# A change to a kernel

A Trainium2 kernel in raw Bass. Each change is traced through the code before it is run; then its result is given, and at the end why.

## The inputs

From the reference program:

~~~python
D_MODEL = 1024
BATCH = 1
SEQ = 256
DEPTH = 1
EPS = 1e-6
CONV_WIDTH = D_MODEL
CONV_K = 3
GDN_HEADS = 8
GDN_DK = 128
GDN_DV = 128
GDN_CONV_K = 4
GDN_CHUNK = 64
GDN_QK = GDN_HEADS * GDN_DK
GDN_VW = GDN_HEADS * GDN_DV
D_FF = 256 * ((8 * D_MODEL // 3 + 255) // 256)
FFN_CONV_K = 3
IN_SPLITS = (CONV_WIDTH, CONV_WIDTH, CONV_WIDTH, GDN_QK, GDN_QK, GDN_VW, GDN_VW, GDN_HEADS, GDN_HEADS, D_MODEL, D_MODEL)
IN_WIDTH = sum(IN_SPLITS)
N_HEADS_A = 8
HEAD_DIM_A = 64
ROPE_DIM_A = HEAD_DIM_A // 4
NOPE_DIM_A = HEAD_DIM_A - ROPE_DIM_A
KV_RANK = 128
IDX_HEADS = 8
IDX_DIM = 32
IDX_ROPE_DIM = IDX_DIM // 4
TOPK_MAX = 256
N_HEADS_B = 8
HEAD_DIM_B = 64
WIDTH_A = N_HEADS_A * HEAD_DIM_A
WIDTH_B = N_HEADS_B * HEAD_DIM_B
MIX_WIDTH = WIDTH_A + WIDTH_B
Q_BLOCK = 128
ROPE_THETA = 500000.0
PEER_HEADS = 8
N_KEYS = 128
N_EXPERTS = N_KEYS * N_KEYS
PEER_KEY_DIM = 128
PEER_TOPK = 16
PEER_CHUNK = 128
IN_COLS = sum(IN_SIZES)
_drawn_inputs = setup_inputs
def setup_inputs(seed=0):
    out = dict(first_inputs(seed))
    for name, value in second_inputs(seed + 1).items():
        if name != "x":
            out[name + "_2"] = value
    return out
def setup_inputs(seed=0):
    import zlib
    import numpy as np
    out = dict(_drawn_inputs(seed))
    spreads = {}
    factors = {'gdn_norm_g': 5.913,
     'norm_ffn_g': 3.335,
     'g_mix_2': 2.732,
     'g_kv_2': 7.882,
     'g_out_a_2': 8.0,
     'g_out_b_2': 8.0,
     'g_ffn_2': 5.813}
    for name, (base, spread) in spreads.items():
        noise = np.random.default_rng([zlib.crc32(name.encode()), seed]).standard_normal(out[name].shape)
        drawn = base * np.exp(spread * noise) if base else spread * noise
        out[name] = jnp.asarray(drawn.astype(out[name].dtype))
    for name, factor in factors.items():
        out[name] = (out[name] * factor).astype(out[name].dtype)
    return out
~~~

## The kernel

This version passes the check below. Parts that the changes do not touch are left out, as marked.

~~~python
from contextlib import ExitStack
import numpy as np
import concourse.bass as bass
from concourse import mybir
F32 = mybir.dt.float32
U32 = mybir.dt.uint32
I32 = mybir.dt.int32
ALU = mybir.AluOpType
ACT = mybir.ActivationFunctionType
AX = mybir.AxisListType
P = 128
S = 256
NT = S // P
D = 1024
KT = D // P
H = 8
# ... lines 17 to 19 left out
TAKE, PK = 64, 16
# ... lines 21 to 25 left out
BANK = 512
# ... lines 27 to 30 left out
C_ID, C_ONE = 0, P
# ... lines 32 to 41 left out
def constant_table():
# ... lines 43 to 53 left out
    key = np.arange(S)[None, :]
# ... lines 55 to 80 left out
NS = 3
# ... lines 82 to 94 left out
class Chain:
# ... lines 96 to 98 left out
        ins.then_inc(self.sem, 1)
        self.n += 1
# ... lines 101 to 106 stand in the diff
def att_tick(step):
    return 30 + 5 * step
# ... lines 109 to 117 stand in the diff
    table, wide, at = {}, 4, PAIR0
    for name in names:
# ... lines 120 to 127 left out
PAIR = pair_table()
# ... lines 129 to 142 left out
        turn, before = held.get(i, (0, None))
# ... lines 144 to 147 left out
def weight_blocks(A):
    w_in = A["w_in"][0].rearrange("(k p) n -> p k n", p=P)
# ... lines 150 to 162 left out
    for half in range(2):
# ... lines 164 to 168 left out
        for half in range(2):
            src = A[w][0].rearrange("(k p) n -> p k n", p=P)[:, :, half * BANK:(half + 1) * BANK]
            add(name, src, KT, BANK, *(("wo_ready", 3 if half == 0 else 1) if name == "wo" else ("pair_ready", 2)))
    up = A["w_up"][0].rearrange("(k p) (g n) -> p k g n", p=P, g=2)
    down = A["w_down"][0].rearrange("(k p) n -> p k n", p=P)
    for m in range(UPS):
        if m in (0, UPS - 1):
            count["pair_ready"] += 1 if m else 4
        add("up", up[:, :, :, 2 * P * m:2 * P * (m + 1)], KT, 4 * P, "pair_ready", 2)
        if m % 2 == 0 and m >= 2:
            add("down", down[:, 2 * m - 4:2 * m, :], 4, D, "down_ready", 2)
    add("down", down[:, FT - 2:FT, :], 2, D, "down_ready", 0)
# ... lines 181 to 187 stand in the diff
    until("vb", w2[:, :, 1976:2488], BANK, "pair_ready", PAIR["vb0"][0] + 1)
    for name, w in (("wout", "w_out_2"), ("wpq", "w_peer_q_2")):
        for half in range(2):
# ... lines 191 to 203 stand in the diff
PIECE_DONE = [("pair_ready", PAIR[n][0] + 1) for n in ("tok1a", "tok1b", "qb1a", "qb1b", "kb1a", "kb1b")] + [
    ("piece_used", 1), ("pair_ready", PAIR["qa1"][0] + 1), ("piece_used", 2), ("pair_ready", PAIR["vb1"][0] + 1),
    ("piece_used", 3), ("wout_ready", 3), ("piece_used", 4), ("wout_ready", 4)] + [
    ("pair_ready", PAIR[f"pq1{j}"][0] + 1) for j in range(4)]
def piece_places():
    out, turns, before = [], [0, 0, 0], [None, None, None]
# ... lines 210 to 213 left out
        before[b] = j
# ... lines 215 to 217 left out
def program(nc, A, out):
    ctx = ExitStack()
    with ctx:
        def sb(name, shape, dt=F32):
            return ctx.enter_context(nc.sbuf_tensor(name, shape, dt))
        def sem(name):
            return ctx.enter_context(nc.semaphore(name))
# ... lines 225 to 228 left out
        hT = sb("hT", [P, KT, S])
        wr = [sb(f"wr{i}", [P, KT * BANK]) for i in range(NS)]
        small = sb("small", [H, 6, S])
# ... lines 232 to 240 left out
        psum = ctx.enter_context(nc.psum_tensor("psum", [P, 8 * BANK], F32))
        bank = [psum[:, i * BANK:(i + 1) * BANK] for i in range(8)]
# ... lines 243 to 245 left out
        ident = cst[:, C_ID:C_ID + P]
        ones = cst[:, C_ONE:C_ONE + P]
        def region(kb, n):
            return arena[:, kb * 256:kb * 256 + n]
# ... lines 250 to 297 left out
        ikT = region(16, S)
        iqT = region(17, 2 * P).rearrange("p (b s) -> p b s", b=2)
# ... lines 300 to 306 stand in the diff
        rtmp = region(28, 4 * 72).rearrange("p (m n) -> p m n", m=4)
        score, work, negA = region(30, S), region(31, S), region(32, S)
        piece = [region(kb0, KT * 256) for kb0 in (50, 58, 66)]
        lgs = [region(66, 4 * 2 * P).rearrange("p (r u s) -> p r u s", r=4, u=2),
               region(66, 2 * 2 * S).rearrange("p (r u s) -> p r u s", r=2, u=2)]
# ... lines 312 to 318 stand in the diff
        iws = sb("iws", [P, NT, H])
        top8 = sb("top8", [P, 8])
# ... lines 321 to 345 left out
        w_in = [sem(f"w_in{i}") for i in range(NS)]
        g_in = [sem(f"g_in{i}") for i in range(SLOTS + sum(JOIN.values()))]
        p_in = [sem(f"p_in{i}") for i in range(3)]
# ... lines 349 to 355 stand in the diff
        ab = wr[6 % NS][:, 0:KT * (32 + H)].rearrange("p (k n) -> p k n", k=KT)
        pieces = [A[f"piece{j}"] for j in range(len(PIECE_FROM))]
        wpq0 = next(i for i, b in enumerate(blocks) if b[0] == "wpq")
        gring = [wr[(wpq0 + i // 2 - 1) % NS][:, (i % 2) * 2 * D:(i % 2 + 1) * 2 * D] for i in range(SLOTS - 1)]
# ... lines 360 to 370 left out
        def emptied(eng, name):
            _, b, turn = PAIR[name]
            eng.wait_ge(bank_free[b], turn + 1)
        def empties(name):
            return bank_free[PAIR[name][1]]
        def vcol(name, i):
            c = VEC[name][0] + i
            return vec[:, c:c + 1]
        block = ctx.enter_context(nc.Block())
        @block.sync
        def _(sp):
            for t in range(NT):
                sp.dma_start(x[:, t, :], A["x"][0, t * P:(t + 1) * P, :]).then_inc(x0_in[t], 16)
            sp.dma_start(cst[:, 0:C_NEG], A["consts"][:, 0:C_NEG]).then_inc(s["const_in"], 16)
            def vector_rows(pieces, signal):
                for name, row, m, r0 in pieces:
# ... lines 387 to 393 left out
                    sp.dma_start(vrow[r:r + m, t, :], src[r0:r0 + m, :]).then_inc(s[signal], 16)
# ... lines 395 to 397 left out
            for i, (name, src, k, cols, _, _) in enumerate(blocks):
                if i >= NS:
                    sp.wait_ge(s[blocks[i - NS][4]], blocks[i - NS][5])
                if i == 12:
                    sp.wait_ge(s["gates_done"], 1)
                    sp.dma_start(kept[:, :, :], small[:, 4:6, :]).then_inc(s["rows_out"], 16)
                    sp.wait_ge(s["rows_out"], 16)
                    sp.dma_start(region(94, 16 * S), kept.rearrange("h g s -> (h g s)").partition_broadcast(P)).then_inc(s["rows_in"], 16)
                if i == 0:
                    for j in range(KT // 2):
                        sp.dma_start(slot(0)[:, 2 * j:2 * j + 2, :], src[:, 2 * j:2 * j + 2, :]).then_inc(first_in[j], 16)
# ... lines 409 to 414 stand in the diff
                        sp.dma_start(half, src[:, :, g, :]).then_inc(w_in[i % NS], 16)
                else:
                    sp.dma_start(slot(i), src).then_inc(w_in[i % NS], 16)
                if i == 1:
                    vector_rows(VEC_PIECES[VEC_FIRST:], "vec_in")
                    for j, par in enumerate(("gdn_A_log", "gdn_dt_bias")):
                        sp.dma_start(gate_par[:, j:j + 1], A[par].rearrange("a h -> h a")).then_inc(s["vec_in"], 16)
                    sp.dma_start(gate_par[:, 3:4], A["b_forget_2"].rearrange("a h -> h a")).then_inc(s["vec_in"], 16)
                    sp.dma_start(posi[:, :], A["positions_2"][0].rearrange("(t p) -> p t", p=P),
                                 allow_slow_non_contiguous=True).then_inc(s["vec_in"], 16)
                if i == 2:
                    sp.dma_start(cst[:, C_NEG:], A["consts"][:, C_NEG:C_END]).then_inc(s["const_rest"], 16)
                    sp.dma_start(early, A["consts"][:, C_END:]).then_inc(s["const_rest"], 16)
                if name == "up":
                    ups += 1
                    for j in ADA_AT.get(ups - 2, ()):
                        if j >= 2:
                            sp.wait_ge(s["ada_used"], j - 1)
                        sp.dma_start(ada[j % 2], w_ada[:, :, j * BANK:(j + 1) * BANK]).then_inc(ada_in[j % 2], 16)
                if name == "tok":
# ... lines 435 to 441 stand in the diff
                        sp.dma_start(keys[:, n * 64:(n + 1) * 64], A[key][0]).then_inc(s["ffg_in"], 16)
                    sp.wait_ge(s["ada_used"], 12)
                    for j in range(2):
                        sp.dma_start(piece_land(j), pieces[j]).then_inc(p_in[j], 16)
                if name == "wo" and blocks[i - 1][0] == "wo":
                    sp.wait_ge(s["mix_done"], 4)
                    sp.dma_start(nfg, A["norm_final_g"].partition_broadcast(P)).then_inc(s["row_in"], 16)
            for j in range(2, len(pieces)):
                b, _, before = PIECE_PLACE[j]
                signal, count = ("pv_ready", UNITS) if before is None else PIECE_DONE[before]
                sp.wait_ge(s[signal], count)
                sp.dma_start(piece_land(j), pieces[j]).then_inc(p_in[b], 16)
            sp.wait_ge(s["eid_done"], H)
            sp.dma_start(gfin, A["g_final_2"].partition_broadcast(P)).then_inc(s["fin_row_in"], 16)
            sp.wait_ge(s["final_done"], 1)
            sp.dma_start(out[0, 0:P, :], x[:, 0, :]).then_inc(s["out_done"], 16)
            for half in range(2):
                sp.wait_ge(s["final_done"], 2 + half)
                c = slice(half * BANK, (half + 1) * BANK)
                sp.dma_start(out[0, P:S, c], x[:, 1, c]).then_inc(s["out_done"], 16)
            sp.wait_ge(s["out_done"], 48)
        @block.tensor
        def _(pe):
            pairs = [0]
            def weights(i):
                pe.wait_ge(w_in[i % NS], landed[i])
# ... lines 468 to 503 left out
                nc.tensor.matmul(bank[p % 4][:, 0:192], mod_pick, mod_sums, start=True, stop=True).then_inc(s["pair_ready"], 1)
            def modulation_rows():
                nc.tensor.transpose(bank[MOD0 % 4][:, 256:288], mod_all[0:32, 64:192], ident[0:32, 0:32]).then_inc(s["mod_turned"], 1)
# ... lines 507 to 533 left out
            nc.tensor.transpose(bank[0][:, 0:P], vrow[:, 0, :], ident).then_inc(s["vt_ready"], 1)
# ... lines 535 to 549 left out
            mm.then_inc(s["vt_ready"], 1)
            for i in range(1, 6):
# ... lines 552 to 559 stand in the diff
            for g in range(2):
                for t in range(NT):
                    mm = nc.tensor.transpose(bank[4][:, t * 16 + g * H:t * 16 + (g + 1) * H],
                                             small[:, 4 + g, t * P:(t + 1) * P], cst[0:H, C_ID:C_ID + H])
# ... lines 564 to 766 left out
            tiles_of = [slice(t * P, (t + 1) * P) for t in range(NT)]
# ... lines 768 to 783 left out
            def by_token(t, name, cols, ticks=()):
                o = claim_bank(f"{name}{t}")
                if t == 0:
                    weights(at[name])
                    for k in range(KT):
                        mm = nc.tensor.matmul(o[:, 0:2 * cols], hT[:, k, tiles_of[t]], slot(at[name])[:, k, :],
                                              start=k == 0, stop=k == KT - 1)
                else:
                    for half in range(2):
                        for k in range(KT):
                            if k % 4 == 0:
                                until(ticks[2 * half + k // 4])
                            if k == 0:
                                w = landed_piece(PIECE[name] + half)
                            mm = nc.tensor.matmul(o[:, half * cols:(half + 1) * cols], hT[:, k, tiles_of[t]], w[:, k, :],
                                                  start=k == 0, stop=k == KT - 1)
                        if half == 0:
                            mm.then_inc(s["piece_used"], 1)
                mm.then_inc(s["pair_ready"], 1)
            def token_half(half):
# ... lines 804 to 810 stand in the diff
                if t == 0:
                    weights(at[name])
                    w = slot(at[name])[:, :, half * 2 * P:(half + 1) * 2 * P]
                else:
                    w = landed_piece(PIECE[name] + half)
                for f in range(2):
                    if f:
                        until(tick)
                    for k in range(KT):
                        mm = nc.tensor.matmul(o[:, f * P:(f + 1) * P], w[:, k, f * P:(f + 1) * P], hT[:, k, tiles_of[t]],
# ... lines 821 to 831 stand in the diff
                for j, src in enumerate((tokp[:, 144:272], tokp[:, 272:400], ikrep, latn)):
                    mm = nc.tensor.transpose(o[:, j * P:(j + 1) * P], src, ident)
# ... lines 834 to 842 left out
            def queries_a(t):
                pe.wait_ge(s["rope_done"], 3 * t + 3)
                o = claim_bank(f"qr{t}")
                for f in range(4):
                    mm = nc.tensor.transpose(o[:, f * P:(f + 1) * P], qtok[:, f * P:(f + 1) * P], ident)
# ... lines 848 to 853 stand in the diff
                    nc.tensor.matmul(o[:, c], wuk[:, 2 * f:2 * f + 2, :], latT, start=True, stop=False, skip_group_check=True)
                    mm = nc.tensor.matmul(o[:, c], krp[:, :, :], ident, start=False, stop=True, skip_group_check=True)
# ... lines 856 to 858 left out
                nc.tensor.matmul(o[:, :], latT, wuv, start=True, stop=True).then_inc(s["pair_ready"], 1)
# ... lines 860 to 879 left out
            def turned(t, unit):
                pe.wait_ge(s["exp_done"], 2 * (UNITS * t + unit + 1))
# ... lines 882 to 888 left out
            def mixed(t, unit):
                br, pr = unit < 4, unit % 4
                if unit == 0:
# ... lines 892 to 894 left out
                    else:
                        for b in (2, 3):
                            pe.wait_ge(bank_free[b], max(v[2] for v in PAIR.values() if v[1] == b) + 1)
# ... lines 898 to 930 left out
            def until(tick):
                while summed[0] < min(tick - LAG, SETS):
                    n = summed[0]
                    summed[0] += 1
                    t, c = divmod(n, P)
                    slot_of, filling, _ = GATHER[n]
                    if n == P:
                        emptied(pe, "ks13a")
                        emptied(pe, "ks13b")
                    pe.wait_ge(g_in[slot_of], 16 * (filling + 1))
                    pe.wait_ge(s["diag_done"], n + 1)
                    for half in range(2):
                        mm = nc.tensor.matmul(bank[(6, 0)[t] + half][:, :], diag[:, n % DIAGS, :],
                                              gring[slot_of][:, D + half * BANK:D + (half + 1) * BANK], start=c == 0, stop=c == P - 1)
                        if n == SETS - 1 and half == 0:
                            mm.then_inc(s["half_done"], 1)
                    mm.then_inc(s["pe_used"], 1)
            for t in range(NT):
                for step in range(UPS - 3, UPS):
# ... lines 950 to 952 left out
                    for r in range(2):
# ... lines 954 to 958 left out
                        for n in range(2):
                            mm = nc.tensor.matmul(bank[4 + 2 * n + t][:, :], act_ffn[:, f, t * P:(t + 1) * P],
                                                  slot(downs_at + (step == UPS - 1))[:, row, n * BANK:(n + 1) * BANK],
                                                  start=False, stop=f == FT - 1)
# ... lines 963 to 974 stand in the diff
                index_scores(0, j)
# ... lines 976 to 1033 left out
            for h, (query, name) in enumerate((("pqz", "ksz"), ("pq00", "ks00"))):
# ... lines 1035 to 1040 left out
                emptied(pe, "key")
                emptied(pe, query)
                for half in range(2):
# ... lines 1044 to 1050 stand in the diff
            token_half(1)
# ... lines 1052 to 1057 stand in the diff
            until(9)
            index_scores(1, 0)
# ... lines 1060 to 1085 left out
            until(T_TURN)
            turn("mb1", 1, 4, 11)
            for q in range(4):
                until(T_WOUT + 3 * q)
                if q == 0:
                    emptied(pe, "mb1")
                w = landed_piece(PIECE["wout"] + q)
                for k in (4, 5, 6, 7, 0, 1, 2, 3):
                    if k == 0 and q == 0:
                        until(T_WOUT + 2)
# ... lines 1096 to 1117 left out
        def _(act):
            chain = Chain(act, s["act_chain"])
            A_ = nc.scalar.activation
            def first_stats():
                A_(stat[:, 4:5], eps[:, 0:1], ACT.Sqrt)
                for t in range(NT):
# ... lines 1124 to 1126 left out
                    A_(stat[:, 4 + t:5 + t], stat[:, t:t + 1], ACT.Sqrt, scale=1.0 / D, bias=eps[:, 0:1]).then_inc(s["rt_done" if t else "rt0_done"], 1)
            def tile_stats(t, ready, each=2):
# ... lines 1129 to 1131 left out
                A_(stat[:, 4 + t:5 + t], stat[:, t:t + 1], ACT.Sqrt, scale=1.0 / D, bias=eps[:, 0:1]).then_inc(s["rt_done"], 1)
            def norm_evac(n, scale, bias=None):
                for b in range(2):
                    act.wait_ge(s["tr_done"], 4 * n + b + 1)
                    for f in range(2):
                        k = 2 * b + f
                        src = bank[4 + b][:, f * S:(f + 1) * S]
                        if bias is None:
                            A_(hT[:, k, :], src, ACT.Copy, scale=scale(k)).then_inc(s["hTa"], 1)
                        else:
                            A_(hT[:, k, :], src, ACT.Identity, scale=scale(k), bias=bias(k)).then_inc(s["hTa"], 1)
# ... lines 1143 to 1156 left out
            act.wait_ge(s["angle_done"], 1)
            A_(trig[:, 3, :], trig[:, 0, :], ACT.Sin).then_inc(s["sin_done"], 1)
# ... lines 1159 to 1165 stand in the diff
            for n in range(2):
                for p in range(12 + 2 * n, 14 + 2 * n):
                    evac(p, zT, 2 * (p - 12), ACT.Silu)
                if n == 0:
                    act.wait_ge(s["gt_done"], 1)
                    A_(egt[:, :], Gtok[:, 1, 0:H], ACT.Exp).then_inc(s["eg_done"], 1)
# ... lines 1172 to 1177 left out
            for b in range(4):
                A_(qd[:, 2 * b:2 * b + 2, :], rows[:, 2 * b:2 * b + 2, 0, P:S], ACT.Exp).then_inc(s["qd_done"], 1)
            for b in range(4):
                act.wait_ge(s["row_done"], b + 1)
                part = DT.rearrange("p (t h) c -> p t h c", t=NT)[:, :, 2 * b:2 * b + 2, :]
                A_(part, part, ACT.Exp).then_inc(s["dexp_done"], 1)
# ... lines 1184 to 1203 left out
            for g in range(4):
                act.wait_ge(s["lq_ready"], 4 + g // 2 + 1)
                A_(Qc[high, 4 * g:4 * g + 4, :], quadrants(g)[high], ACT.Copy, scale=-1.0).then_inc(s["lq_used"], 1)
# ... lines 1207 to 1225 left out
            A_(sums[2], bank[4][:, :], ACT.Sqrt, scale=1.0 / P, bias=eps[:, 0:1]).then_inc(s["osqrt_done"], 1)
# ... lines 1227 to 1238 left out
            def turn_evac(name, t, scale, bias=None):
                act.wait_ge(s["pair_ready"], filled(name))
                for k in range(4):
                    src = bank_of(name)[:, k * P:(k + 1) * P]
                    dst = hT[:, (4 if name == f"mb{t}" else 0) + k, t * P:(t + 1) * P]
                    if bias is None:
                        ins = A_(dst, src, ACT.Copy, scale=scale(k))
                    else:
                        ins = A_(dst, src, ACT.Identity, scale=scale(k), bias=bias(k))
                    if k == 3:
                        ins.then_inc(empties(name), 1)
            def copy_bank(name, dst, cols, scale=1.0, func=ACT.Copy, first=0, free=True):
                act.wait_ge(s["pair_ready"], filled(name))
                src = bank_of(name)[:, first:first + cols]
                if len(dst.shape) == 3:
                    src = src.rearrange("p (a c) -> p a c", a=dst.shape[1])
                elif len(dst.shape) == 4:
                    src = src.rearrange("p (a b c) -> p a b c", a=dst.shape[1], b=dst.shape[2])
                ins = A_(dst, src, func, scale=scale)
                if free:
                    ins.then_inc(empties(name), 1)
# ... lines 1260 to 1263 left out
            def latent_stats(t):
# ... lines 1265 to 1267 left out
                A_(stat[:, 10 + t:11 + t], stat[:, 8 + t:9 + t], ACT.Sqrt, scale=1.0 / P, bias=eps[:, 0:1]).then_inc(s["lat_rt"], 1)
            def forget(t):
                c = slice(t * P, (t + 1) * P)
                act.wait_ge(s["fb_dve"], t + 1)
                chain(A_(small[:, 2, c], small[:, 1, c], ACT.Exp))
                chain.wait()
                A_(small[:, 1, c], small[:, 2, c], ACT.Ln, bias=1.0).then_inc(s["fb_act"], 1)
# ... lines 1275 to 1278 left out
            def copy_q(t, half):
                copy_bank(f"qb{t}{'ab'[half]}", qb[:, 2 * half:2 * half + 2, :], 2 * P, scale=0.125)
            def copy_k(t, half):
                copy_bank(f"kb{t}{'ab'[half]}", kb[:, 2 * half:2 * half + 2, t * P:(t + 1) * P], 2 * P)
            def exps(t, unit):
                br, pr = int(unit < 4), unit % 4
                emptied(act, f"lg{t}{unit}")
                for f, h in enumerate(att_heads(pr)):
# ... lines 1287 to 1289 left out
                    A_(part, part, ACT.Exp, scale=-1.0, bias=amax[:, m:m + 1], accum_out=ssum[:, c:c + 1]).then_inc(s["exp_done"], 1)
            def copy_turned(t, unit):
                ring = (4, 2)[t]
                act.wait_ge(s["pair_ready"], filled(f"pT{t}{unit}"))
                if unit >= ring:
                    act.wait_ge(s["pv_ready"], UNITS * t + unit - ring + 1)
                A_(pTs[t][:, unit % ring, :], bank_of(f"pT{t}{unit}")[:, 0:2 * (t + 1) * P], ACT.Copy).then_inc(empties(f"pT{t}{unit}"), 1)
            def branch_stats(t, br):
                c = 2 * t + 1 - br
                if t:
                    act.wait_ge(s["orow_done"], c - 1)
                else:
                    act.wait_ge(s["xn_done"], 7 + c)
                chain(A_(rls[0].rearrange("p r u s -> p (r u s)")[:, 0:BANK], xn[:, t, br * BANK:(br + 1) * BANK], ACT.Square,
                         accum_out=stat[:, 16 + c:17 + c]))
                chain.wait()
                A_(stat[:, 20 + c:21 + c], stat[:, 16 + c:17 + c], ACT.Sqrt, scale=1.0 / BANK, bias=eps[:, 0:1]).then_inc(s["oss_done"], 1)
# ... lines 1307 to 1314 left out
            def soften(head):
# ... lines 1316 to 1318 left out
                A_(mine, mine, ACT.Exp).then_inc(s["soft_done"], 1)
# ... lines 1320 to 1325 left out
            def until(tick):
                while laid[0] < min(tick - 1, SETS):
                    n = laid[0]
                    laid[0] += 1
                    if n % PK == 5 and n // PK + 1 < 2 * H:
                        soften(n // PK + 1)
                    if n == P + 40:
                        tile_stats(0, "x_final")
                    expert_gelu(n)
            tile_stats(0, "x2_done")
            tile_stats(0, "fin_done", 1)
# ... lines 1337 to 1346 stand in the diff
                copy_bank(f"sc0{'abcd'[j]}", rls[0][:, j, :, :], 2 * P, scale=IDX ** -0.5, func=ACT.Relu)
            copy_k(0, 0)
# ... lines 1349 to 1381 left out
            A_(stat[:, 4:5], amax[:, 2:3], ACT.Sqrt, scale=1.0 / D, bias=amax[:, 3:4]).then_inc(s["rt_done"], 1)
# ... lines 1383 to 1390 left out
            for j in range(1, 4):
                copy_peer(0, j)
                copy_scores(0, j)
# ... lines 1394 to 1405 stand in the diff
            def copy_relu(j):
# ... lines 1407 to 1425 left out
            for step in range(UNITS + 1):
                until(att_tick(step) + 3)
                if step == 1:
                    copy_bank("qr1", qa, BANK)
                if step >= 1:
# ... lines 1431 to 1442 stand in the diff
            copy_bank("g1a", hT[:, 0:4, P:S], BANK)
# ... lines 1444 to 1459 left out
            A_(stat[:, 5:6], amax[:, 2:3], ACT.Sqrt, scale=1.0 / D, bias=amax[:, 3:4]).then_inc(s["rt_done"], 1)
        @block.vector
        def _(dve):
# ... lines 1463 to 1537 left out
            chain(V.tensor_tensor(ang[:, :, last], ang[:, :, last], turns[:, :, first], ALU.add))
            chain.wait()
# ... lines 1540 to 1545 stand in the diff
            V.tensor_tensor(small[:, 1, :], small[:, 0, :], small[:, 2, :], ALU.min).then_inc(s["ab_dve"], 1)
            dve.wait_ge(s["ab_act"], 1)
            chain(V.scalar_tensor_tensor(out=small[:, 3, :], in0=small[:, 0, :], scalar=0.0, in1=small[:, 1, :],
# ... lines 1549 to 1644 left out
            def by_token(n):
                g = n % 4
                t, h0 = g // 2, 4 * (g % 2)
                dve.wait_ge(s["tok_ready"], n + 1)
                src = bank[4 + g][:, :].rearrange("p (h c) -> p h c", h=4)
                if n < 4:
                    scale, dst = Gtok[:, t, H + h0:H + h0 + 4], Vb[:, 4 * g:4 * g + 4, :]
                elif t == 0:
                    scale, dst = DT[:, h0:h0 + 4, P - 1], Kd[:, h0:h0 + 4, :]
                else:
                    scale, dst = kbs[:, h0:h0 + 4], Kb[:, h0:h0 + 4, :]
                V.tensor_tensor(dst, src, scale.unsqueeze(2).to_broadcast([P, 4, P]), ALU.mult).then_inc(s["tok_done"], 1)
# ... lines 1657 to 1797 left out
            def turn_evac(name, t):
                dve.wait_ge(s["pair_ready"], filled(name))
                for k in range(4, KT):
                    ins = V.tensor_scalar(hT[:, k, t * P:(t + 1) * P], bank_of(name)[:, (k - 4) * P:(k - 3) * P],
                                          modc[:, 1, k:k + 1], modc[:, 0, k:k + 1], ALU.mult, ALU.add)
                    if k == KT - 1:
                        ins.then_inc(empties(name), 1)
# ... lines 1805 to 1817 left out
            def rotate_tok(t):
                emptied(dve, ("tok0", "tok1b")[t])
                rotate(t, tokp[:, 144:432].rearrange("p (h n) -> p h n", n=IDX), H + 1, IROPE // 2, 8)
                dve.wait_ge(s["rope_done"], 3 * t + 1)
                rotate(t, tokp[:, P:P + ROPE].unsqueeze(1), 1, ROPE // 2, 0)
                dve.wait_ge(s["rope_done"], 3 * t + 2)
                chain(V.tensor_copy(krp[:, :, 0:ROPE], tokp[:, P:P + ROPE].unsqueeze(1).to_broadcast([P, 2, ROPE])))
                chain(V.tensor_copy(ikrep.rearrange("p (r n) -> p r n", r=4), tokp[:, 400:432].unsqueeze(1).to_broadcast([P, 4, IDX])))
                chain(V.tensor_scalar(iws[:, t, :], tokp[:, 432:440], H ** -0.5, None, ALU.mult))
                dve.wait_ge(s["lat_rt"], t + 1)
                chain(V.reciprocal(stat[:, 12 + t:13 + t], stat[:, 10 + t:11 + t]))
                chain.wait()
                V.tensor_scalar(latn, tokp[:, 0:P], stat[:, 12 + t:13 + t], None, ALU.mult).then_inc(s["lat_done"], 1)
# ... lines 1831 to 1833 left out
            def forget_logits(t):
                c = slice(t * P, (t + 1) * P)
                dve.wait_ge(s["pair_ready"], filled(f"fb{t}"))
                V.tensor_scalar(small[:, 0, c], bank_of(f"fb{t}")[0:H, 0:P], gate_par[:, 3:4], -1.0, ALU.add,
                                ALU.mult).then_inc(empties(f"fb{t}"), 1)
                emptied(dve, f"fb{t}")
                chain(V.tensor_scalar(small[:, 2, c], small[:, 0, c], -1.0, None, ALU.mult))
                chain.wait()
                V.tensor_tensor(small[:, 1, c], small[:, 0, c], small[:, 2, c], ALU.min).then_inc(s["fb_dve"], 1)
# ... lines 1843 to 1895 left out
            def branch_rows(t, br):
# ... lines 1897 to 1902 left out
                V.tensor_tensor(xn[:, t, br * BANK:(br + 1) * BANK].rearrange("p (h n) -> p h n", h=H),
                                bank[(4, 2)[t] + br][:, :].rearrange("p (h n) -> p h n", h=H),
                                ssum[:, 32 + b * H:32 + (b + 1) * H].unsqueeze(2).to_broadcast([P, H, 64]),
                                ALU.mult).then_inc(s["orow_done" if t else "xn_done"], 1)
            def branch_norm(t, br):
                c = 2 * t + 1 - br
                dve.wait_ge(s["oss_done"], c + 1)
                dve.wait_ge(s["orow_done"], c - 1)
# ... lines 1911 to 1926 left out
            def scaled_add(c, first, ready):
# ... lines 1928 to 1930 left out
                for n in range(2):
                    cols = slice(n * BANK, (n + 1) * BANK)
# ... lines 1933 to 1963 left out
            def route(head, step):
                t, h = divmod(head, H)
                cols = slice(h * PK, (h + 1) * PK)
# ... lines 1967 to 2009 left out
                if step == 9:
                    chain.wait()
                    chain(V.max_index(bpos[:, second], best[:, second], sums))
                    V.tensor_scalar(gsoft[:, t, cols], best[:, 0:PK], best[:, 0:1], None, ALU.subtract).then_inc(s["best_done"], 1)
# ... lines 2014 to 2037 left out
                if step == 16:
                    chain.wait()
                    V.tensor_copy(eid[:, t, cols], pick[:, 0, 0:PK]).then_inc(s["eid_done"], 1)
# ... lines 2041 to 2059 left out
            def until(tick):
                while dotted[0] < min(tick, SETS):
                    n = dotted[0]
                    dotted[0] += 1
                    t, c = divmod(n, P)
                    if n < 5:
                        for step in (range(9), (9, 10), (11, 12), (13, 14), (15, 16))[n]:
                            route(1, step)
                    if n == LAG:
                        for step in range(3):
                            softmax_sum(0, step)
                    if n >= PK + 4 and (n - 4) % PK == 0 and (n - 4) // PK + 1 < 2 * H:
                        route((n - 4) // PK + 1, STEPS - 1)
                    if n >= 4 and 2 <= (n - 4) // PK + 2 < 2 * H:
                        route((n - 4) // PK + 2, (n - 4) % PK)
                    if n % PK in (8, 9, 10) and n // PK + 1 < 2 * H:
                        softmax_sum(n // PK + 1, n % PK - 8)
                    if n == P + 36:
                        gated_add(0, "pe_used", (P, P), 3, "x_final", (6, 7))
                    if n == P + 52:
                        finish(0)
                    if c == 0:
                        dve.wait_ge(s["h2_done"], t + 1)
                    slot_of, filling, _ = GATHER[n]
                    dve.wait_ge(g_in[slot_of], 16 * (filling + 1))
                    V.tensor_tensor_reduce(gring[slot_of][:, 0:D], h2[t], gring[slot_of][:, 0:D], 1.0, 0.0, ALU.mult, ALU.add,
                                           dots[:, t, c:c + 1]).then_inc(s["dot_done"], 1)
            finish_block(0)
            turn_evac("h0b", 0)
            finish_block(1)
# ... lines 2090 to 2100 stand in the diff
            mask_scores(0)
            take_round(0)
# ... lines 2103 to 2125 left out
            scaled_add(1, 4, "wout_ready")
            first_peer_rows()
# ... lines 2128 to 2137 stand in the diff
            until(15)
            index_sum(1, 1)
# ... lines 2140 to 2150 left out
            for unit in range(UNITS):
# ... lines 2152 to 2157 left out
                if unit < 3:
                    until(att_tick(unit) + 3)
# ... lines 2160 to 2172 stand in the diff
            until(T_WOUT + 13)
            peer_rows(1)
# ... lines 2175 to 2193 left out
        def _(pool):
# ... lines 2195 to 2230 left out
            pool.dma_start(acc[0:1, :], A["b_ada_2"]).then_inc(s["acc_in"], 16)
# ... lines 2232 to 2251 left out
            for n in range(SETS):
# ... lines 2253 to 2259 left out
                elif n == 3:
                    pool.wait_ge(s["pair_ready"], filled("pq01"))
                elif n == 5:
                    pool.wait_ge(s["pair_ready"], filled("pq03"))
                elif n == SLOTS:
                    pool.wait_ge(s["h2_done"], 1)
                elif n in JOIN:
                    if JOIN[n] == 3:
                        pool.wait_ge(s["pv_ready"], 2 * UNITS)
# ... lines 2269 to 2288 left out
    both = np.concatenate([inputs["peer_u_2"][0], inputs["peer_v_2"][0]], axis=1)
# ... lines 2290 to 2299 left out
~~~

## The check

Each version is built for the chip and then run in the instruction-level simulator with its race detector on. The run must end, and the outputs must be finite and agree with the reference within bounds. A version can fail by a data race, a semaphore race, a deadlock, NaN or inf, wrong values, a read of memory that it has not written, or a refusal by the build. The simulator fills memory that was never written with NaN and refuses most reads of bytes that still belong to an earlier tile.

## Change 1, to the kernel above

~~~diff
--- before.py
+++ after.py
@@ -101,6 +101,7 @@
     def wait(self):
         self.eng.wait_ge(self.sem, self.n)
 PAIR0 = 71
+TOK = 440 + H
 UNITS = 8
 STEPS = 17
 T_TURN, T_WOUT, T_QUERY = 77, 78, 94
@@ -109,9 +110,9 @@
 def att_heads(pr):
     return (4 * (pr % 2) + pr // 2, 4 * (pr % 2) + pr // 2 + 2)
 def pair_table():
-    names = ("h0a h0b tok0 fb0 key qb0a idx0 qb0b sc0a sc0b sc0c sc0d kb0a kb0b lg00 lg01 qa0 lg02 pT00 kn0 va0 lg03 pT01 pT02 qr0 pT03 vb0 "
-             "lg04 lg05 pT04 lg06 pT05 lg07 mb0 pT06 pT07 h1a h1b ma0 tok1a g0a g0b pqz ksza kszb pq00 ks00a ks00b fb1 pq01 ks01a ks01b pq02 ks02a ks02b pq03 ks03a ks03b "
-             "tok1b qb1a idx1 qb1b sc1a sc1b kb1a kb1b sc1c sc1d qa1 kn1 va1 vb1 | "
+    names = ("h0a h0b tok0 key qb0a fb0 idx0 qb0b sc0a sc0b sc0c sc0d kb0a kb0b lg00 lg01 qa0 lg02 pT00 kn0 va0 lg03 pT01 pT02 qr0 pT03 vb0 "
+             "lg04 lg05 pT04 lg06 pT05 lg07 mb0 pT06 pT07 h1a h1b ma0 tok1a g0a g0b pqz ksza kszb pq00 ks00a ks00b pq01 ks01a ks01b pq02 ks02a ks02b pq03 ks03a ks03b "
+             "tok1b qb1a fb1 idx1 qb1b sc1a sc1b kb1a kb1b sc1c sc1d qa1 kn1 va1 vb1 | "
              "lg10 lg11 qr1 pT10 lg12 pT11 lg13 pT12 lg14 pT13 lg15 pT14 lg16 pT15 lg17 pT16 pT17 mb1 ma1 g1a g1b "
              "pq10 ks10a ks10b pq11 ks11a ks11b pq12 ks12a ks12b pq13 ks13a ks13b").split()
     turns = [len(range(b, PAIR0, 4)) for b in range(4)]
@@ -181,7 +182,7 @@
     w2 = A["w_in_2"][0].rearrange("(k p) n -> p k n", p=P)
     def until(name, src, n, signal, count):
         out.append((name, src, KT, n, signal, count))
-    until("tok", w2[:, :, 512:952], 440, "pair_ready", PAIR["tok0"][0] + 1)
+    until("tok", w2[:, :, 512:952], TOK, "pair_ready", PAIR["tok0"][0] + 1)
     until("qb", w2[:, :, 952:1464], BANK, "pair_ready", PAIR["qb0b"][0] + 1)
     until("kb", w2[:, :, 1464:1976], BANK, "pair_ready", PAIR["kb0b"][0] + 1)
     until("qa", w2[:, :, 0:512], BANK, "pair_ready", PAIR["qa0"][0] + 1)
@@ -191,13 +192,16 @@
             src = A[w][0].rearrange("(k p) n -> p k n", p=P)[:, :, half * BANK:(half + 1) * BANK]
             until(name, src, BANK, *(("wout_ready", half + 1) if name == "wout" else ("pair_ready", PAIR[f"pq0{2 * half + 1}"][0] + 1)))
     return out
-PIECE_FROM = [("w_in_2", 512, 220), ("w_in_2", 732, 220)]
+PIECE_FROM = [("w_in_2", 512, 220), ("w_in_2", 732, TOK - 220)]
 PIECE_FROM += [("w_in_2", c + h, 256) for c in (952, 1464, 0, 1976) for h in (0, 256)]
 PIECE_FROM += [(w, c, 256) for w in ("w_out_2", "w_peer_q_2") for c in range(0, D, 256)]
 def piece_rows(inputs):
     out = []
     for w, c, n in PIECE_FROM:
-        block = inputs[w][0][:, c:c + n].reshape(KT, P, n)
+        cols = np.arange(c, c + n)
+        if (w, c) == ("w_in_2", 732):
+            cols[TOK - 220 - H:] = np.arange(2488, 2488 + H)
+        block = inputs[w][0][:, cols].reshape(KT, P, n)
         out.append(np.ascontiguousarray(block.transpose(1, 0, 2).reshape(P, KT * n)))
     return out
 PIECE = {"tok": 0, "qb": 2, "kb": 4, "qa": 6, "vb": 8, "wout": 10, "wpq": 14}
@@ -300,7 +304,7 @@
         latT, latn = region(18, 2 * P)[:, 0:P], region(18, 2 * P)[:, P:2 * P]
         qa = region(19, 4 * P).rearrange("p (f s) -> p f s", f=4)
         qb = region(21, 4 * P).rearrange("p (f s) -> p f s", f=4)
-        tokp = region(23, 440)
+        tokp = region(23, TOK)
         qtok = region(25, BANK)
         krp = region(27, P).rearrange("p (f n) -> p f n", f=2)
         ikrep = region(27, 2 * P)[:, P:2 * P]
@@ -312,7 +316,6 @@
         pTs = [region(70, 4 * 2 * P).rearrange("p (r c) -> p r c", r=4), region(70, 2 * 2 * S).rearrange("p (r c) -> p r c", r=2)]
         rls = [region(74, 8 * P).rearrange("p (r u s) -> p r u s", r=4, u=2), region(74, 4 * S).rearrange("p (r u s) -> p r u s", r=2, u=2)]
         wuk, wuv = region(106, H * 64).rearrange("p (h n) -> p h n", h=H), region(108, BANK)
-        fbw = sb("fbw", [P, KT, H])
         posi = sb("posi", [P, NT], I32)
         trig = sb("trig", [P, 4, NT * 24])
         amax = sb("amax", [P, 32])
@@ -349,7 +352,7 @@
         bank_free = [sem(f"bank_free{i}") for i in range(4)]
         blocks = weight_blocks(A)
         first_in = [sem(f"first_in{j}") for j in range(KT // 2)]
-        landed = [16 * sum(2 if b[0] in ("up", "ab") else 1 for b in blocks[i % NS or NS:i + 1:NS]) for i in range(len(blocks))]
+        landed = [16 * sum(2 if b[0] in ("up", "ab", "tok") else 1 for b in blocks[i % NS or NS:i + 1:NS]) for i in range(len(blocks))]
         def slot(i):
             k, n = blocks[i][2:4]
             return wr[i % NS][:, 0:k * n].rearrange("p (k n) -> p k n", k=k)
@@ -409,6 +412,10 @@
                 elif name == "ab":
                     for g in range(2):
                         sp.dma_start(ab[:, :, 32 * g:32 * g + H], src[:, :, g * H:(g + 1) * H]).then_inc(w_in[i % NS], 16)
+                elif name == "tok":
+                    sp.dma_start(slot(i)[:, :, 0:440], src).then_inc(w_in[i % NS], 16)
+                    fb = A["w_in_2"][0].rearrange("(k p) n -> p k n", p=P)[:, :, 2488:2488 + H]
+                    sp.dma_start(slot(i)[:, :, 440:TOK], fb).then_inc(w_in[i % NS], 16)
                 elif name == "up":
                     for g in range(2):
                         half = slot(i)[:, :, g * 2 * P:(g + 1) * 2 * P]
@@ -435,7 +442,6 @@
                     sp.wait_ge(s["wuk_zero"], 1)
                     sp.dma_start(wuk[:, :, ROPE:], A["w_uk_2"][0]).then_inc(s["small_in"], 16)
                     sp.dma_start(wuv, A["w_uv_2"][0].rearrange("r h n -> r (h n)")).then_inc(s["small_in"], 16)
-                    sp.dma_start(fbw[:, :, :], A["w_in_2"][0].rearrange("(k p) n -> p k n", p=P)[:, :, 2488:2496]).then_inc(s["small_in"], 16)
                     sp.wait_ge(s["mod_part"], 12)
                     sp.dma_start(gffn, A["g_ffn_2"][0].partition_broadcast(P)).then_inc(s["ffg_in"], 16)
                     for n, key in enumerate(("peer_keys1_2", "peer_keys2_2")):
@@ -552,8 +558,12 @@
                 wide(i, hT)
             weights(6)
             pe.wait_ge(s["vt_done"], 2)
-            for k in range(KT):
-                mm = nc.tensor.matmul(bank[4][0:32 + H, 0:S], ab[:, k, :], hT[:, k, :], start=k == 0, stop=k == KT - 1)
+            for k in range(KT // 2):
+                for g in range(2):
+                    for half in range(2):
+                        o = 64 * g + 32 * half
+                        mm = nc.tensor.matmul(bank[4][o:o + H, 0:S], ab[:, half * KT // 2 + k, 32 * g:32 * g + H], hT[:, half * KT // 2 + k, :],
+                                              start=k == 0, stop=k == KT // 2 - 1)
             mm.then_inc(s["ab_ready"], 1)
             wide(7, hT)
             pe.wait_ge(s["gates_done"], 1)
@@ -804,7 +814,7 @@
                 o = claim_bank("tok1" + "ab"[half])
                 w = landed_piece(PIECE["tok"] + half)
                 for k in range(KT):
-                    mm = nc.tensor.matmul(o[:, 0:220], hT[:, k, tiles_of[1]], w[:, k, :], start=k == 0, stop=k == KT - 1)
+                    mm = nc.tensor.matmul(o[:, 0:(220, TOK - 220)[half]], hT[:, k, tiles_of[1]], w[:, k, :], start=k == 0, stop=k == KT - 1)
                 mm.then_inc(s["pair_ready"], 1)
             def by_feature(t, name, half, tick=0):
                 o = claim_bank(f"{name}{t}{'ab'[half]}")
@@ -821,11 +831,9 @@
                                               start=k == 0, stop=k == KT - 1)
                 mm.then_inc(s["pair_ready"], 1)
             def forget(t):
+                emptied(pe, ("tok0", "tok1b")[t])
                 o = claim_bank(f"fb{t}")
-                pe.wait_ge(s["small_in"], 48)
-                for k in range(KT):
-                    mm = nc.tensor.matmul(o[0:H, 0:P], fbw[:, k, :], hT[:, k, tiles_of[t]], start=k == 0, stop=k == KT - 1)
-                mm.then_inc(s["pair_ready"], 1)
+                nc.tensor.matmul(o[0:H, 0:P], tokp[:, 440:TOK], ident, start=True, stop=True).then_inc(s["pair_ready"], 1)
             def index_rows(t):
                 pe.wait_ge(s["lat_done"], t + 1)
                 o = claim_bank(f"idx{t}")
@@ -848,6 +856,7 @@
                 mm.then_inc(s["pair_ready"], 1)
             def keys_a(t):
                 emptied(pe, f"idx{t}")
+                pe.wait_ge(s["small_in"], 32)
                 o = claim_bank(f"kn{t}")
                 for f in range(4):
                     c = slice(f * P, (f + 1) * P)
@@ -963,12 +972,12 @@
                 mm.then_inc(s["down_ready"], 1)
             emptied(pe, "h0a")
             emptied(pe, "h0b")
-            by_token(0, "tok", 220)
-            forget(0)
+            by_token(0, "tok", TOK // 2)
             pe.wait_ge(s["ffg_in"], 48)
             o = claim_bank("key")
             nc.tensor.transpose(o[:, 0:P], keys, ident).then_inc(s["pair_ready"], 1)
             by_feature(0, "qb", 0)
+            forget(0)
             index_rows(0)
             by_feature(0, "qb", 1)
             for j in range(4):
@@ -1044,7 +1053,6 @@
                     o = claim_bank(name + "ab"[half])
                     r = slice(64 * half, 64 * half + 64)
                     nc.tensor.matmul(o[:, 0:P], qpT[r, h, :], keysT[r, :], start=True, stop=True).then_inc(s["pair_ready"], 1)
-            forget(1)
             for j in range(1, 4):
                 peer_queries(0, j)
                 key_scores(0, j)
@@ -1052,6 +1060,7 @@
             until(3)
             by_feature(1, "qb", 0, 4)
             until(6)
+            forget(1)
             index_rows(1)
             until(7)
             by_feature(1, "qb", 1, 8)
@@ -1159,7 +1168,7 @@
             act.wait_ge(s["vt_done"], 2)
             act.wait_ge(s["ab_dve"], 1)
             chain(A_(gate_par[:, 2:3], gate_par[:, 0:1], ACT.Exp))
-            chain(A_(small[:, 5, :], bank[4][32:32 + H, 0:S], ACT.Exp, scale=-1.0))
+            chain(A_(small[:, 5, :], small[:, 5, :], ACT.Exp, scale=-1.0))
             chain(A_(small[:, 2, :], small[:, 1, :], ACT.Exp))
             chain.wait()
             A_(small[:, 1, :], small[:, 2, :], ACT.Ln, bias=1.0).then_inc(s["ab_act"], 1)
@@ -1337,10 +1346,10 @@
             turn_evac("h0a", 0, mod_scale, mod_shift)
             tile_stats(1, "x2_done")
             tile_stats(1, "fin_done", 1)
-            copy_bank("tok0", tokp, 440)
+            copy_bank("tok0", tokp, TOK)
             latent_stats(0)
+            copy_q(0, 0)
             forget(0)
-            copy_q(0, 0)
             copy_index(0)
             copy_q(0, 1)
             for j in range(4):
@@ -1394,12 +1403,13 @@
                 if j == 1:
                     soften(0)
             until(3)
-            copy_bank("tok1b", tokp[:, 220:440], 220)
+            copy_bank("tok1b", tokp[:, 220:TOK], TOK - 220)
             until(6)
-            forget(1)
             copy_q(1, 0)
             until(8)
             copy_index(1)
+            until(10)
+            forget(1)
             until(11)
             copy_q(1, 1)
             until(12)
@@ -1431,12 +1441,11 @@
                     copy_turned(1, step - 1)
                 if step < UNITS:
                     exps(1, step)
-                if step == 6:
-                    branch_stats(1, 1)
-            until(att_tick(UNITS + 1) + 3)
+            branch_stats(1, 1)
+            until(T_TURN + 1)
+            turn_evac("mb1", 1, lambda k: vcol("g_out_b_2", k))
+            until(T_TURN + 2)
             branch_stats(1, 0)
-            until(T_TURN + 2)
-            turn_evac("mb1", 1, lambda k: vcol("g_out_b_2", k))
             until(T_WOUT + 12)
             tile_stats(1, "x3_done")
             until(T_QUERY - 1)
@@ -1540,6 +1549,10 @@
             V.tensor_scalar(trig[:, 0, :], trig[:, 0, :], 3.1415925, -3.1415925, ALU.min, ALU.max).then_inc(s["angle_done"], 1)
             dve.wait_ge(s["ab_ready"], 1)
             chain(V.tensor_scalar(small[:, 0, :], bank[4][0:H, 0:S], gate_par[:, 1:2], None, ALU.add))
+            chain(V.tensor_copy(small[:, 5, :], bank[4][64:64 + H, 0:S]))
+            chain.wait()
+            chain(V.tensor_tensor(small[:, 0, :], small[:, 0, :], bank[4][32:32 + H, 0:S], ALU.add))
+            chain(V.tensor_tensor(small[:, 5, :], small[:, 5, :], bank[4][96:96 + H, 0:S], ALU.add))
             chain.wait()
             chain(V.tensor_scalar(small[:, 2, :], small[:, 0, :], -1.0, None, ALU.mult))
             chain.wait()
@@ -2090,11 +2103,11 @@
             dve.wait_ge(s["act_done"], UPS)
             chain(V.memset(krp[:, :, :], 0.0))
             dve.wait_ge(s["sin_done"], 1)
-            rotate_tok(0)
-            forget_logits(0)
             dve.wait_ge(s["ffg_in"], 48)
             dve.wait_ge(s["pair_ready"], filled("key"))
             V.tensor_copy(keysT[:, :], bank_of("key")[:, 0:P]).then_inc(empties("key"), 1)
+            rotate_tok(0)
+            forget_logits(0)
             forget_sums(0)
             for j in range(4):
                 index_sum(0, j)
@@ -2128,10 +2141,11 @@
             peer_evac(0)
             for step in range(STEPS):
                 route(0, step)
-            forget_logits(1)
             until(4)
             rotate_tok(1)
-            until(10)
+            until(8)
+            forget_logits(1)
+            until(12)
             forget_sums(1)
             until(14)
             index_sum(1, 0)
@@ -2160,13 +2174,12 @@
                     take_round(1)
                     until(att_tick(unit) + 4)
                     take_round(1)
-            until(att_tick(UNITS - 1) + 3)
+            until(att_tick(UNITS) + 6)
             branch_norm(1, 1)
             until(att_tick(UNITS + 1) + 2)
             branch_rows(1, 0)
-            until(att_tick(UNITS + 1) + 5)
+            until(T_TURN + 4)
             branch_norm(1, 0)
-            until(T_TURN + 2)
             gain_evac(1)
             until(T_WOUT + 11)
             gated_add(1, "wout_ready", (3, 4), 0, "x3_done", (2, 3))
~~~

### Trace

1. Hunks in order.
- `TOK = 448`; `pair_table` moves `fb0` after `qb0a` and `fb1` after `qb1a`, shifting banks and turns in `PAIR`.
- The `tok` slot widens to 448 columns, piece 1 to 228 (last 8 from column 2488); `tokp` becomes 448 wide; `fbw` goes.
- `landed` counts two DMAs for `tok`; SP issues both on `w_in`; `small_in` loses one DMA.
- The `ab` product becomes four matmul groups in `bank[4]` at partitions 0, 32, 64, 96.
- `token_half` width; PE `forget` becomes one matmul of `tokp[:, 440:TOK]` with `ident`; `keys_a` waits `small_in` 32; `forget(0)`, `forget(1)` move on PE.
- ACT: `Exp` of `small[:, 5, :]` in place; wider `copy_bank`; `forget` moves; `branch_stats(1, 1)`, `turn_evac("mb1")`, `branch_stats(1, 0)` reordered.
- DVE: one copy and two adds from `bank[4]`; the `keysT` copy moves ahead; `forget_logits(1)`, `forget_sums(1)`, `branch_norm(1, ·)` move.

2. The `ab` groups. Outputs are `o = 0, 32, 64, 96`, 8 partitions each, columns 0:256. At `k=0` all four have `start=True`. The Trainium skill, page "PSUM — Partial Sum Buffer", states that a first matmul clears bits only over the bank on the quadrants it writes, so groups in different quadrants are independent. All operands span 128 partitions, so these are column tiles, which may share a bank. `ab[:, :, 0:8]` and `ab[:, :, 32:40]` are the columns the `ab` DMAs write. `half=0` sums k 0..3 and `half=1` sums k 4..7; `ab_ready` sits on the last matmul, and matmuls complete in program order.

3. The DVE merge. After `ab_ready`, `small[:,0]` = partitions 0:8 + bias and `small[:,5]` = partitions 64:72; `chain.wait()`; the adds of 32:40 and 96:104; `chain.wait()`. Each add has one SBUF and one PSUM tensor input, within the limit of one PSUM input, and the equal-partition check concerns SBUF inputs. ACT reads `small[:,5]` after `act.wait_ge(s["ab_dve"], 1)`, raised after both waits. ACT no longer reads `bank[4]` here.

4. Widths. `tok0`: `2 * (TOK // 2) = 448 ≤ 512`; slot `8 × 448 = 3584 ≤ 4096`; piece 1 `8 × 228 = 1824 ≤ 2048`. `tokp` from `23 × 256` ends at 6336, below `qtok` at 6400. In `piece_rows`, `cols[220:]` has 8 entries. Two DMAs for `tok` match the 2 in `landed`. `piece_land` and `landed_piece` are left out.

5. `small_in`. Two DMAs remain (`wuk`, `wuv`), total 32. `keys_a` waits 32 before reading `wuk`; `kn` precedes `va` in the names, so the `wuv` read follows that wait on PE.

6. PE `forget`. `emptied(pe, "tok0")` is raised by ACT's copy into `tokp`, so columns 440:448 are written. `tokp[:, 440:448].T @ ident` gives 8 × 128, the layout `forget_logits` reads. Is `tokp` rewritten under the `fb0` read? The next writer of columns 440:448 is the `tok1b` copy, which waits on a `pair_ready` count past `fb0`. For t=1, PE order `tok1b, qb1a, fb1, idx1` matches the names. `forget(1)` follows PE `until(6)`, which sums sets below `6 - LAG`; ACT's `tok1b` copy follows ACT `until(3)`, so it does not depend on PE's later work. DVE `forget_logits(1)` at tick 8, ACT `forget(1)` at 10, `forget_sums(1)` at 12 ascend in order.

7. DVE start of tile 0. The `key` copy needs `filled("key")`, which PE raises before `qb0a` and `fb0`. `rotate_tok(0)` needs `lat_rt`, raised by `latent_stats(0)` ahead of ACT's `copy_q(0, 0)` and `forget(0)`. ACT `forget(0)` waits `fb_dve`, which needs `fb0`, which needs only the `tok0` copy and its bank claim. Each wait has its producer earlier in the chain.

8. The tail on ACT. `att_tick(8) = 70`, `att_tick(9) = 75`, `T_TURN = 77`. New ACT order: `until(73)`, `copy_turned(1, 7)`, `branch_stats(1, 1)`, `until(78)`, `turn_evac("mb1")`, `until(79)`, `branch_stats(1, 0)`. `branch_stats(1, 1)` has `c = 2`, waits `orow_done ≥ 1`, raises `oss_done` to 3. DVE: `until(76)`, `branch_norm(1, 1)` waits `oss_done ≥ 3`; `until(77)`, `branch_rows(1, 0)` raises `orow_done` to 2; `until(81)`, `branch_norm(1, 0)` with `c = 3` waits `oss_done ≥ 4` and `orow_done ≥ 2`.

9. Is there a cycle through `mb1`? ACT's `turn_evac("mb1")` now precedes `branch_stats(1, 0)`. PE runs `until(T_TURN)` then `turn("mb1", 1, 4, 11)`. `until(77)` needs `diag_done` for sets below `77 - LAG`, whose dots DVE issues by `until(76)` or `until(77)`; the latter follows `branch_norm(1, 1)`, which needs only `branch_stats(1, 1)`. The body of `turn` is left out. Its arguments (first block 4, count 11) and `branch_stats`' `xn_done ≥ 7 + c` fit tile-0 rows at 7, 8, tile-0 peer rows at 9, 10, `branch_norm(1, 1)` at 11. So `mb1` needs branch 1 only. In the names, `ma1` comes after `mb1`, and it is `ma1` that belongs to branch 0.

10. Ticks after the turn. ACT `until(78)` lays sets below 77, needing dots 0..76, issued by DVE `until(77)`. ACT `until(79)` needs dot 77, issued in DVE `until(81)`, after `branch_rows(1, 0)`. DVE `until(81)` needs gathers up to set 80, whose slots are freed by `pe_used`. PE after `mb1` runs `until(78)`, `emptied(pe, "mb1")`, `until(80)`, all before any branch-0 result is printed as needed; `until(80)` sums below `80 - LAG`, within ACT's 78 laid sets for `LAG ≥ 2`. The old DVE order reached `until(80)` before `branch_norm(1, 0)`; the new one needs one more set. `LAG`, `SLOTS`, `JOIN` and the gather waits are left out, so the ring depth cannot be counted. `until(T_TURN + 2)` removed before `gain_evac(1)` is covered by `until(81)`.

11. Data in the tail. `branch_stats` squares into `rls[0]` (region 74), the same scratch as before, with `chain.wait()` after each. `turn_evac("mb1")` writes `hT[:, 4:8, 128:256]` after `filled("mb1")`, one tick earlier; PE reads it after `emptied(pe, "mb1")`. `mb1` transposes `xn[:, 1, 512:1024]`, while `branch_stats(1, 0)` reads columns 0:512.

12. Bank shifts. From `fb1`'s old place to its new one the names move by one position; claims and releases go through `PAIR`, `claim_bank` and `empties`. The two `ks` halves remain in consecutive, separately claimed pairs. The table loop is left out.

13. Weighing. No printed line shows a fault. The riskiest new access is the four interleaved groups in `bank[4]`, closed by their separate quadrants and by `dve.wait_ge(s["ab_ready"], 1)`; next is ACT's in-place `Exp`, closed by `ab_dve`. What remains open is the gather depth at tick 81 and the builder's handling of the column tile at partition 96, neither decided by printed lines. The forecast is a pass.

Verdict before the run: it passes the check (chance of passing: 66 in 100).

### Result

The version failed with a data race.

~~~text
PsumBankConflict: PSUM bank conflict (core 0): PE WRITE(psum) and the earlier DVE READ(psum) both use PSUM bank 2, partitions 0-31, and nothing orders them: the earlier instruction is DVE instruction #1182 and engine PE is only synchronized with DVE instructions through #1180.
Prior Instruction I-7065 : DVE TensorTensor wait:S[dve_chain]>=728 out=[dt.float32@xc_set+2048:[[3072, 128], [1, 512]]] in=[dt.float32@psum_set+1024:[[4096, 128], [1, 512]], dt.float32@ssum_set+40:[[64, 128], [1, 8], [0, 64]]] op=AluOpType.mult  update:S[orow_done]++1
Current Instruction I-3170 :  PE Matmult wait:S[p_in0]>=80 out=[dt.float32@psum_set+1024:[[4096, 128], [1, 256]]] in=[dt.float32@arena_set+13824:[[28160, 128], [1, 256]], dt.float32@hT_set+1152:[[2048, 128], [1, 128]]] start_tensor_calc=True stop_tensor_calc=False tile_size=(128, 128) tile_position=(0, 0) 
~~~

## Trying a fix

The read is DVE's `branch_rows(1, 0)`: `bank[(4, 2)[t] + br]` is bank 2 and it raises `orow_done` to 2. The write is PE's `wout` product at `q == 0`, `k == 4`: 13824 is `piece[0]` at 12800 plus 4 × 256, and 1152 is `hT` block 4 of tile 1. Its printed guard, `emptied(pe, "mb1")`, formerly followed ACT's `branch_stats(1, 0)`, which waits `orow_done >= 2`. The change moved `turn_evac("mb1", ...)` ahead of that call, so `mb1` now proves only count 1, enough for bank 3 but not bank 2. PE must wait for count 2 itself before this product. A wait there keeps the new ACT order and leaves the `mb1` transposes free; the later products follow it in PE's queue.

~~~diff
--- before.py
+++ after.py
@@ -1099,4 +1099,5 @@
                 if q == 0:
                     emptied(pe, "mb1")
+                    pe.wait_ge(s["orow_done"], 2)
                 w = landed_piece(PIECE["wout"] + q)
                 for k in (4, 5, 6, 7, 0, 1, 2, 3):
~~~

Count 2 is the last of the two `orow_done` increments and sits on the reading instruction, so the bank 2 read is finished before the write. DVE reaches it after `until(77)`, needing no result of the `wout` product; the old order imposed the same dependency at this place. The remaining risk is left-out code: another access once ordered by the same detour through ACT, or the gather depth at tick 81. That risk is moderate. Chance of passing: 83 in 100.

The patched version passed the check.

The pass confirms that PE's missing wait for `orow_done` at 2 was the race and that it closes no wait cycle. It does not settle the gather depth in general, and the patched version was not run on a chip. The patch cures the fault. PE cannot start `wout` before the bank 2 read ends, an overlap that was never sound. The wait could also stand just before the first product. That this product writes bank 2 rests on the message, since its line is left out.

## Why change 1 failed

The deciding rule is in the Trainium skill, page "PSUM — Partial Sum Buffer": two engines on one bank and quadrant must be ordered by semaphores. That order may pass through a third engine, as it did before the change.

A chip would be exposed too (not run): an overlap raises `PSUM_COLLISION`, and an early `start=True` write replaces columns 0:256 before DVE reads them.

The trace in hindsight. Step 11 is true in what it says, but incomplete. It examined the earlier `turn_evac("mb1")` only for `hT` and `xn`: "PE reads it after `emptied(pe, "mb1")`". It did not ask what else this release guarded. Step 9 tested the swap for a cycle only, and step 10's "all before any branch-0 result is printed as needed" looked at data flowing to PE, not at banks that PE overwrites. No step listed the waits that used to stand ahead of the `mb1` release.

Step 8 held the pieces but never set down that `branch_stats(1, 0)` waits `orow_done ≥ 2`. The printed `branch_rows` reads bank 2 for t=1, br=0. The matmul's destination line is left out, but `gated_add(1, "wout_ready", (3, 4), 0, "x3_done", (2, 3))` points to banks 2 and 3, by analogy with `(6, 7)` for tile 0.

Step 13's forecast of a pass was false. So was its list of what remained open: the bank that the `wout` product writes, whose line is left out, and its order after the read in `branch_rows(1, 0)` belonged there too. The two points it did name, the gather depth at tick 81 and the column tile at partition 96, did not stop the patched version.

To carry over. When a release such as `empties("mb1")` moves ahead of a wait on the same engine, list what that wait passed on to whoever waits for the release. Check everything that the waiting engine touches next against the earlier accesses of other engines that the wait had ordered. In PSUM, compare by bank and quadrant.
